# A change to a kernel

A Trainium2 kernel in Tile. Each change is traced through the code before it is run; then its result is given, and at the end why.

## The inputs

From the reference program:

~~~python
D_MODEL = 1024
BATCH = 1
SEQ = 512
DEPTH = 1
GRID_W = 64
D_MIX = D_MODEL
EPS = 1e-6
CONV_W = 256
CONV_K = 3
NA_HEADS = 4
NA_DH = 64
NA_W = NA_HEADS * NA_DH
NA_KH = 8
NA_KW = 16
GDN_HEADS = 4
GDN_DK = 128
GDN_DV = 128
GDN_W = GDN_HEADS * GDN_DV
GDN_CONV_K = 3
GDN_CHUNK = 64
GDN_QKV = 2 * GDN_HEADS * GDN_DK + GDN_W
IN_SPLITS = (CONV_W, CONV_W, CONV_W, NA_W, NA_W, NA_W, GDN_QKV, GDN_W, 2 * GDN_HEADS, 2 * GDN_HEADS)
D_IN = 3 * CONV_W + 3 * NA_W + GDN_QKV + GDN_W + 4 * GDN_HEADS
N_GROUPS = 4
EXPERTS_PER_GROUP = 8
N_EXPERTS = N_GROUPS * EXPERTS_PER_GROUP
TOP_K = 2
D_EXPERT = 512
MOE_BLOCK = 256
CHUNK = 64
HEAD_DIM = 64
N_HEADS_FOX = 8
N_HEADS_CHUNK = 8
WIDTH_FOX = N_HEADS_FOX * HEAD_DIM
WIDTH_CHUNK = N_HEADS_CHUNK * HEAD_DIM
LEFT_CHUNKS = 8
BAND_CHUNKS = LEFT_CHUNKS + 1
REL_CLIP = 128
Q_BLOCK = 128
D_FF = 2816
CONV_WIDTH = 3
LN_EPS = 1e-5
N_MOD = 6
PROJ_COLS = sum(PROJ_SIZES)
_drawn_inputs = setup_inputs
def setup_inputs(seed=0):
    out = dict(first_inputs(seed))
    for name, value in second_inputs(seed + 1).items():
        if name != "x":
            out[name + "_2"] = value
    return out
def setup_inputs(seed=0):
    import zlib
    import numpy as np
    out = dict(_drawn_inputs(seed))
    spreads = {}
    factors = {'norm_mix_w': 4.857,
     'norm_ffn_w': 15.078,
     'na_rpb': 50.373,
     'gdn_a_log': 2.99,
     'gdn_norm_w': 41.841,
     'router_group_b': 64.0,
     'router_expert_b': 64.0,
     'rel_bias_2': 5.837,
     'conv_b_2': 8.0,
     'b_ada_2': 6.537,
     'ln1_b_2': 5.416,
     'ln2_b_2': 5.681}
    for name, (base, spread) in spreads.items():
        noise = np.random.default_rng([zlib.crc32(name.encode()), seed]).standard_normal(out[name].shape)
        drawn = base * np.exp(spread * noise) if base else spread * noise
        out[name] = __import__('jax').numpy.asarray(drawn.astype(out[name].dtype))
    for name, factor in factors.items():
        out[name] = (out[name] * factor).astype(out[name].dtype)
    return out
~~~

## The kernel

This version passes the check below. Parts that the changes do not touch are left out, as marked.

~~~python
import math
from contextlib import ExitStack, contextmanager
import concourse.bass as bass
import concourse.tile as tile
from concourse import bass_utils, mybir
from concourse._compat import with_exitstack
F32 = mybir.dt.float32
F32R = mybir.dt.float32r
BF16 = mybir.dt.bfloat16
I32 = mybir.dt.int32
AF = mybir.ActivationFunctionType
OP = mybir.AluOpType
AX = mybir.AxisListType
P = 128
T = 512
D = 1024
KT = D // P
NTT = T // P
NEG = -1.0e30
CAP = 64
NE = 32
NS, NS2, NS3 = 3, 5, 2
XLAG = 2
NPRE = 4
NOV = 2
# ... lines 26 to 42 stand in the diff
WB = 4
LEAD = 12.0
LA = 4
AE = (0, 0, 1, 1)
QB, PTB, NCB = 12, 4, 4
NR = T // CAP - 1
# ... lines 49 to 58 left out
def order_tiles(spec):
    c, out = {}, []
    for ch in spec:
        i = c[ch] = c.get(ch, -1) + 1
        out.append(("g", "kqv".index(ch), i) if ch in "kqv" else ("c", i // 3, i % 3) if ch == "c" else (ch, i, 0))
    return out
TILES = order_tiles(ORD)
_COLS = {}
# ... lines 67 to 73 stand in the diff
_ROWS = {}
_n = 0
for _name, _w in (("dtb", 8), ("alog", 8), ("rbias", 36), ("bf", 8), ("iota", 32), ("e512", 32)):
    _ROWS[_name] = (_n, _n + _w)
    _n += _w
NROW = _n
_CM = {n: i for i, n in enumerate(("LT", "GT", "LE", "GE", "L16", "L32", "L64"))}
NCM = len(_CM)
class Plan:
    def __init__(self):
        self.st, self.now, self.at = [], 0.0, {}
    def add(self, prio, gen, after=0.0):
        self.st.append([prio, len(self.st), self.now + after, gen, ()])
        self.st.sort(key=lambda s: s[:2])
    def done(self, name, after=0.0):
        self.at[name] = self.now + after
    def run(self):
        while self.st:
            best, soon = None, 1e9
            for s in self.st:
                if any(n not in self.at for n in s[4]):
                    continue
                r = max([s[2]] + [self.at[n] for n in s[4]])
                if r <= self.now:
                    best = s
                    break
                soon = min(soon, r)
            if best is None:
                assert soon < 1e9, [(s[0], s[4]) for s in self.st]
                self.now = soon
                continue
            c = next(best[3], None)
            if c is None:
                self.st.remove(best)
            elif isinstance(c[0], str):
                best[4], best[2] = c, self.now
            else:
                self.now += c[0]
                best[2], best[4] = self.now + c[1], ()
def run_all(*gens):
    for g in gens:
        for _ in g:
            pass
@with_exitstack
def kernel_body(ctx: ExitStack, tc: tile.TileContext, a: dict, out, dbg=None, stop=99):
    nc = tc.nc
    PSUM = bass.MemoryType.PSUM
    def open_pool(name, stack=None, **kw):
        s = ExitStack() if stack is None else stack
        return s, s.enter_context(tc.tile_pool(name=name, bufs=1, reuse_waits="tile", **kw))
    const = ctx.enter_context(tc.tile_pool(name="const", bufs=1))
    stream = ctx.enter_context(tc.tile_pool(name="stream", bufs=NS))
    ps = ctx.enter_context(tc.tile_pool(name="ps", bufs=8, space=PSUM))
    small = ctx.enter_context(tc.tile_pool(name="small", bufs=3))
    dpool = ctx.enter_context(tc.tile_pool(name="rows_dram", bufs=1, space=bass.MemoryType.DRAM))
    uid = [0]
    def nm(s):
        uid[0] += 1
        return f"{s}_{uid[0]}"
    def bank():
        return ps.tile([P, 512], F32, tag="b", name=nm("b"))
    def wtile(src, pool=None, tag="ws"):
        kw = {"xs": {"bufs": 2}, "kg": {"bufs": 1}, "we": {"bufs": NE4}}.get(tag, {})
        t = (pool or stream).tile([P, 2048], F32, tag=tag, name=nm(tag), **kw)
        n = 1
        for x in src.shape[1:]:
            n *= x
        v = t[:, :n]
        if len(src.shape) == 4:
            v = v.rearrange("p (a b c) -> p a b c", a=src.shape[1], b=src.shape[2])
        elif len(src.shape) == 3:
            v = v.rearrange("p (a b) -> p a b", a=src.shape[1])
        nc.sync.dma_start(v, src)
        return v
    def mm(o, l, r, start, stop):
        nc.tensor.matmul(o, l, r, start=start, stop=stop)
    def stt(o, i0, s, i1, op0, op1, **kw):
        return nc.vector.scalar_tensor_tensor(o, i0, s, i1, op0=op0, op1=op1, **kw)
    def tt(o, i0, i1, op, eng=None):
        (eng or nc.vector).tensor_tensor(o, i0, i1, op)
    def ts_(o, i0, s1, s2, op0, op1=None, eng=None):
        if op1 is None:
            (eng or nc.vector).tensor_scalar(o, i0, s1, None, op0=op0)
        else:
            (eng or nc.vector).tensor_scalar(o, i0, s1, s2, op0=op0, op1=op1)
    def f32v(x):
        return x.bitcast(F32)
    ENG = (mybir.EngineType.PE, mybir.EngineType.DVE, mybir.EngineType.Activation)
# ... lines 162 to 165 left out
    def in_order(chain=True, ENG=ENG):
        traced = nc.cur_bb.bb.instructions
        last = traced[-1]
        yield
        n = next(k for k in reversed(range(len(traced))) if traced[k] is last) + 1
        prev = {}
        for i in reversed(traced[:n]):
            if i.engine in ENG and i.engine not in prev:
                prev[i.engine] = i
                if len(prev) == len(ENG):
                    break
        for i in traced[n:]:
            if i.engine in ENG:
                if i.engine in prev:
                    order(i, prev[i.engine])
                if chain:
                    prev[i.engine] = i
# ... lines 183 to 188 left out
    ident = const.tile([P, P], F32, name="ident")
    ones = const.tile([P, P], F32, name="ones")
# ... lines 191 to 195 left out
    def col(n, i=None, w=1):
        s, e = _COLS[n]
        return cols[:, s:e] if i is None else cols[:, s + i:s + i + w]
# ... lines 199 to 206 left out
    def row_dram(colv, n, pool, scale=1.0):
        tp = bank()
        nc.tensor.transpose(tp[0:n, 0:colv.shape[0]], colv, ident)
        t = pool.tile([n, P], F32, name=nm("rt"))
# ... lines 211 to 247 left out
    def square(pool, t):
        s_ = pool.tile([P, T], F32, tag="sq", name=nm("sq"), bufs=3)
# ... lines 250 to 260 left out
        for _ in range(3):
# ... lines 262 to 264 left out
    def split(hi, lo, src, leng=None):
        nc.scalar.copy(hi, src)
        tt(lo, src, f32v(hi), OP.subtract, leng)
    class Act:
        def __init__(self, pool, n, tag, bufs):
            self.hi, self.lo = [], []
            for _ in range(n):
                self.hi.append(pool.tile([P, T], F32R, tag=tag, name=nm(tag), bufs=bufs))
                self.lo.append(pool.tile([P, T], F32R, tag=tag, name=nm(tag), bufs=bufs))
    def wsplit(pool, src, shape, bufs, leng=None):
# ... lines 275 to 302 left out
        nc.scalar.activation(t1, t1, AF.Exp, scale=-1.0)
# ... lines 304 to 314 left out
    def c2(name, shape=(P, T), dt=F32):
        return CN.tile(list(shape), dt, tag="t2", name=nm(name), bufs=8)
    def c4(name, shape, dt=F32R):
        return c4p[1].tile(list(shape), dt, tag="w4", name=nm(name), bufs=2 * NW)
    def csplit(src, shape, leng=None):
# ... lines 320 to 325 left out
        nc.scalar.activation(t, x, AF.Tanh, scale=0.5)
# ... lines 327 to 336 left out
    def ada(pool, wname, mod, b, w=None):
        w = wtile(a[wname][b]) if w is None else w
        for j in range(2):
            sc = pool.tile([P, D], BF16, tag="adascr", name=nm("adascr"))
# ... lines 341 to 362 left out
        def tile(shape, dt, tag=None, name=None, bufs=None):
            return ht(tag or name, dt)
# ... lines 365 to 375 left out
    def begin_front():
# ... lines 377 to 413 left out
        rs = small.tile([P, NTT], F32, tag="rs", name=nm("rs"), bufs=2)
# ... lines 415 to 475 left out
            ada_next.append((wn_, md, b, wtile(a[wn_][b]) if wn_ != "c2" else None))
# ... lines 477 to 479 left out
        for _ in range(n):
# ... lines 481 to 496 left out
    def nat_out():
# ... lines 498 to 506 left out
        for jp in range(2):
            nv = ht("nv").rearrange("p (j f) -> p j f", j=2)
            for i in range(2):
                src = nvd[:, 16 * (2 * jp + i):16 * (2 * jp + i) + 16, :].rearrange("r c f -> c r f")
# ... lines 511 to 537 left out
        nc.scalar.activation(o, src, AF.Copy, scale=taps[1])
# ... lines 539 to 547 left out
    def post_nqk(i, o):
        t = na["qk"[i % 2]][i // 2] = c2("nqk")
        nc.scalar.activation(t.rearrange("p (c r) -> p r c", r=8), o.rearrange("p (r c) -> p r c", r=8), AF.Copy,
                             scale=(1.0 if i % 2 else 0.125))
# ... lines 552 to 558 left out
    def post_kqv2(kind, h, cv):
# ... lines 560 to 574 left out
        sc = 1.0 if kind == 0 else float(P)
# ... lines 576 to 599 left out
    def na_units():
# ... lines 601 to 603 left out
        def finish(x):
# ... lines 605 to 613 left out
            for t in range(t0, t1 + 1):
                d_, s_ = PT[t][:, (i - first[t]) * P:(i - first[t] + 1) * P], tp[:, (t - t0) * P:(t - t0 + 1) * P]
# ... lines 616 to 637 left out
        for h in range(4):
# ... lines 639 to 641 left out
            PT = [ht("PT") for _ in range(4)]
# ... lines 643 to 681 left out
    def prep(h):
        C = hs[h]
# ... lines 684 to 718 left out
        X = F1.tile([64, 16, 16], F32, tag="Xb", name=nm("Xb"), bufs=1)
# ... lines 720 to 728 left out
        XT = F1.tile([64, 16, 16], F32, tag="XbT", name=nm("XbT"), bufs=1)
# ... lines 730 to 745 left out
    def levels(h):
        C = hs[h]
        for n in ("L16", "L32", "L64"):
            bt = []
            for d in range(2):
# ... lines 751 to 753 left out
                BT = ht4("BT")
# ... lines 755 to 757 left out
            for d in range(2):
                X, XT, BT = C["X"][d], C["XT"][d], bt[d]
# ... lines 760 to 770 left out
                    nc.tensor.transpose(o[:, c * P:(c + 1) * P], C["X"][d][:, c], ident)
# ... lines 772 to 776 left out
    def scan(h):
        C = hs[h]
        Y = C["Y"]
        yield from need("v%d" % h)
        oN = ht4("oN")
        S = [None, None]
# ... lines 783 to 816 left out
                    Sn = F1.tile([P, P], F32, tag="S%d" % d, name=nm("S"), bufs=2)
# ... lines 818 to 854 left out
    def chain(*gs):
        for g_ in gs:
            yield from g_
# ... lines 858 to 918 left out
    def na_all():
        yield from need("m%d" % ORD.rindex("n"))
        yield 0.0, 2.0
        for _ in na_units():
            yield 1.5, L_NA
    with in_order(False, (mybir.EngineType.SP,)):
# ... lines 925 to 928 left out
        plan.run()
# ... lines 930 to 935 left out
    moe = ExitStack()
    stream2 = moe.enter_context(tc.tile_pool(name="stream2", bufs=NS2, reuse_waits="tile"))
    moe, M = open_pool("moe", moe)
# ... lines 939 to 942 left out
    class C2:
        @staticmethod
        def tile(shape, dt, tag=None, name=None, bufs=None):
            return c2(tag or name, shape, dt)
# ... lines 947 to 964 stand in the diff
    m0, M0 = open_pool("moe0")
    wr = M0.tile([P, KT, 64], F32, name="wr")
    nc.sync.dma_start(wr, a["w_r"])
    msk = M0.tile([P, P], F32, name="msk")
    nc.sync.dma_start(msk, a["cmat"][:, 1, :])
    codes = M0.tile([P, NR + 2, NE], F32, name="codes")
    nc.sync.dma_start(codes.rearrange("p r e -> p (r e)"), a["codes"].broadcast_to([P, (NR + 2) * NE]))
    xt = [M.tile([P, 4, T], F32, tag="xs", name=nm("xt"), bufs=2) for _ in range(2)]
# ... lines 973 to 975 left out
    xb = big.rearrange("p a b -> p (a b)").rearrange("p (j f) -> p j f", j=NTT)
    xsum = RunSum(C2, KT)
# ... lines 978 to 983 left out
    def x1_turn(m):
        tp = bank()
        for j in range(NTT):
            nc.tensor.transpose(tp[:, j * P:(j + 1) * P], xt[m][:, j * P:(j + 1) * P], ident)
        for jp in range(2):
            src = tp[:, jp * 256:jp * 256 + 256].rearrange("p (j f) -> p j f", j=2)
            d_ = xb[:, 2 * jp:2 * jp + 2, m * P:(m + 1) * P]
            if jp or m >= KT - XLAG:
# ... lines 992 to 997 stand in the diff
                w = st["wo"] if m == 0 else wtile(a["w_outT"][m // 2])
            wh, wl = wo_ahead.pop(0) if wo_ahead else csplit(w[:, m % 2], [P, KT, P])
            o = proj_T(wh, wl, yA, KT, KO)
            stt(xt[m], o, mods[:, 16 + m:17 + m], xt[m], OP.mult, OP.add)
            xsum.add(square(C2, xt[m]))
        if m == 0:
            with in_order(False):
                sel = M0.tile([P, 36], F32, name="sel")
                tt(sel, ident[:, 0:36], ident[:, 64:100], OP.add)
                stt(ab[:, 8:16], mods[:, 32:40], 1.0, col("nffn"), OP.add, OP.mult)
                pc = bank()
                for k in NT8:
                    mm(pc[:, 0:36], mods[:, 24 + k:25 + k].to_broadcast([P, P]), wr[:, k, 0:36], k == 0, k == KT - 1)
                lg0 = M0.tile([P, 36], F32, name="lg0")
                tt(lg0, pc[:, 0:36], row("rbias"), OP.add)
                tt(wr, wr, ab[:, 8:16][:, :, None].to_broadcast([P, KT, 64]), OP.mult)
                nc.sync.dma_start(G2, row_dram(mods[:, 40:48], 8, C2).broadcast_to([P, D]))
        if m >= XLAG:
# ... lines 1016 to 1021 stand in the diff
        for m in range(KT - XLAG, KT):
            x1_turn(m)
        dump("x1n", xb)
        m0.close()
        moe.close()
        ya.close()
# ... lines 1028 to 1033 stand in the diff
    for j in range(NTT):
        mm(pt[:, j * 36:(j + 1) * 36], pls[:, j * P:(j + 1) * P], sel, True, True)
    lg = M0.tile([P, NTT, 36], F32, name="lg")
    tt(lg, pt[:, :144].rearrange("p (j e) -> p j e", j=NTT), rs[:, :, None].to_broadcast([P, NTT, 36]), OP.mult)
# ... lines 1038 to 1043 stand in the diff
    def bcl(x, w):
        return x.to_broadcast([P, NTT, w])
    def first_max(vals, w, mx, oh):
        nc.vector.tensor_reduce(mx[:, :, 0], vals, axis=AX.X, op=OP.max)
        t = s3("fm", w)
        idx = s3("ix")
        io = row("iota")[:, None, :w].to_broadcast([P, NTT, w])
        tt(t, vals, bcl(mx, w), OP.is_lt)
        stt(t, t, 1000.0, io, OP.mult, OP.add)
        nc.vector.tensor_reduce(idx[:, :, 0], t, axis=AX.X, op=OP.min)
        tt(oh, io, bcl(idx, w), OP.is_equal)
# ... lines 1055 to 1059 left out
    ts_(pen, og, 1.0, -NEG, OP.subtract, OP.mult)
    tt(el.rearrange("p j (q e) -> p (j q) e", q=4), lg[:, :, 4:36].rearrange("p j (q e) -> p j q e", q=4),
       pen.rearrange("p j q -> p (j q)")[:, :, None].to_broadcast([P, NTT * 4, 8]), OP.add)
# ... lines 1063 to 1067 left out
    Ab = M0.tile([P, NTT, 32], BF16, name="Ab")
    tt(Ab, A1, A2, OP.add)
    ltb = M0.tile([P, P], BF16, name="ltb")
    nc.vector.tensor_copy(ltb, msk)
    onb = M0.tile([P, P], BF16, name="onb")
    nc.vector.tensor_copy(onb, ones)
# ... lines 1074 to 1080 left out
    key = s3("key", 32)
    tt(key, pr_[:, :128].rearrange("p (j e) -> p j e", j=NTT),
       row("e512")[:, None, :].to_broadcast([P, NTT, 32]), OP.add)
    for i, A in enumerate((A1, A2)):
        t = s3("kt", 32)
# ... lines 1086 to 1152 stand in the diff
        nc.gpsimd.indirect_dma_start(out=yd[:, :], out_offset=bass.IndirectOffsetOnAxis(ap=ri[:np_, h:h + 1], axis=0),
                                     in_=Y[:np_], in_offset=None, bounds_check=2 * T - 1, oob_is_err=False)
    seq, nis = list(WSEQ), [0]
# ... lines 1156 to 1163 stand in the diff
        if c != "x":
            seq.append(c)
        pool, tag = {"s": (stream, "ws"), "t": (stream2, "ws2"), "u": (st3[0], "ws3"), "x": (M, "xs"), "k": (M, "kg"),
                     "e": (EX, "we")}[c]
        return wtile(src, pool, tag)
    def wexp(src):
        return ahead.pop(0) if ahead else issue(src)
# ... lines 1171 to 1175 left out
    def order_w(us_):
        for i, u in enumerate(us_):
            for q in range(2):
                yield from wreq(u, q)
            if i:
                yield from wreq(us_[i - 1], 2)
        yield from wreq(us_[-1], 2)
    def static(e):
        return lambda: [[a[n][e, q] for q in range(2)] for n in ("ew1", "ew3", "ew2")]
# ... lines 1185 to 1193 stand in the diff
        nc.vector.tensor_reduce(pg[:, :, 0], eg4, axis=AX.X, op=OP.add)
        nc.vector.reciprocal(pg, pg)
        gt = M.tile([P, 2, NTT], F32, name="gt")
        ex = s3("ex")
        tt(ex, m2, m1, OP.subtract)
# ... lines 1199 to 1202 left out
        tt(gt[:, 0, :], pg[:, :, 0], dn[:, :, 0], OP.mult)
        tt(gt[:, 1, :], gt[:, 0, :], ex[:, :, 0], OP.mult)
        dump("K", K)
        dump("gt", gt)
    def expert(xs, sl, u, wexp=wexp):
        n = sl.stop - sl.start
        r = [slice(0, n), slice(P - n, P)]
        b = [bank(), bank()]
        for kh in range(2):
            w1, w3 = [wexp(x) for x in wreq(u, kh)]
            for i in range(4):
                k = 4 * kh + i
                mm(b[0][r[0], :], xs[:, k, sl], w1[:, i, :], k == 0, k == KT - 1)
                mm(b[1][r[1], :], xs[:, k, sl], w3[:, i, :], k == 0, k == KT - 1)
            if kh == 0:
                yield
        s_, g_ = c2("sil", (n, 512)), c2("ge", (n, 512))
        nc.scalar.activation(s_, b[0][r[0], :], AF.Silu)
        tt(g_, s_, b[1][r[1], :], OP.mult)
        yield
        tp = bank()
        for k in range(4):
            nc.tensor.transpose(tp[:, k * n:(k + 1) * n], g_[:, k * P:(k + 1) * P], ident[0:n, 0:n])
        gT = c2("gT", (P, 4 * n)).rearrange("p (k s) -> p k s", k=4)
        nc.scalar.copy(gT.rearrange("p k s -> p (k s)"), tp[:, :4 * n])
        yield
        b = [bank(), bank()]
        w2s = wreq(u, 2)
        for kh in range(2):
            w2 = wexp(w2s[kh])
            for i in range(2):
                k = 2 * kh + i
                for q in range(2):
                    mm(b[q][r[q], :], gT[:, k, :], w2[:, i, q * 512:(q + 1) * 512], k == 0, k == 3)
        yield [b[q][r[q], :] for q in range(2)]
# ... lines 1238 to 1248 stand in the diff
            tt(Y[r, f_], b[q], G2[r, f_], OP.mult)
    def evac_y(b, Yh, Yl, gsl, r, leng):
        for q in range(2):
            y, f_ = c2("y")[r], slice(q * 512, (q + 1) * 512)
            stt(y, b[q], gsl[r], G2[r, f_], OP.mult, OP.mult)
            split(Yh[r, f_], Yl[r, f_], y, leng)
    def scatter(Yh, Yl, S, js=range(NTT)):
        for j in js:
            for q in range(2):
                f_ = slice(q * 512, (q + 1) * 512)
                b = bank()
                mm(b, S[:, j * P:(j + 1) * P], Yh[:, f_], True, False)
                mm(b, S[:, j * P:(j + 1) * P], Yl[:, f_], False, True)
                tt(xb[:, j, f_], xb[:, j, f_], b, OP.add)
# ... lines 1263 to 1265 left out
                            max_val=NE - 1, engines=(mybir.EngineType.SP,))
        return [[a[n][bass.ds(ev, 1), q].rearrange("o p a b -> (o p) a b") for q in range(2)]
                for n in ("ew1", "ew3", "ew2")]
    late = []
    def results(u, b):
# ... lines 1271 to 1279 stand in the diff
        if "Y" not in ps_:
            ps_["Y"] = out_tile()
        evac(b, ps_["Y"], r)
        if r.stop == P:
            send(ps_["Y"], made[ps_["grp"]][2]["ri"], ps_["h"])
# ... lines 1285 to 1293 stand in the diff
            h(0)
            x = expert(u["xs"](), u["sl"], u)
            next(x)
            h(1)
            if prev:
                next(prev[1])
            h(2)
            next(x)
            h(3)
            if prev:
                results(prev[0], next(prev[1]))
                if "after" in prev[0]:
                    prev[0]["after"]()
            prev = u, x
        end(prev)
    def listing():
        with tc.issue_after(last[0].ins):
            cntf = M0.tile([P, NE], F32, name="cntf")
            nc.vector.tensor_copy(cntf, pr_[:, 128:160])
            ones_r = M0.tile([P, NR * NE], F32, name="ones_r")
            nc.vector.memset(ones_r, 1.0)
            where = M0.tile([P, NR + 2, NE], F32, name="where")
            fl = M0.tile([P, NR, NE], F32, name="fl")
            for r in range(NR):
                ts_(fl[:, r, :], cntf, float(CAP * (r + 1)), None, OP.is_gt)
            two, one, nt, no = [M0.tile([P, NE], F32, name="l%d" % i) for i in range(4)]
# ... lines 1320 to 1326 left out
            ts_(nt, nt, -2.0, float(NSG + 2 * NOV + 1), OP.mult, OP.add)
            tt(nt, nt, two, OP.mult)
            ex1 = M0.tile([P, NE], F32, name="ex1")
            ts_(ex1, no, -float(NSG + 1), 0.0, OP.add, OP.max)
# ... lines 1331 to 1333 left out
            ts_(ex1, where[:, 0, :], float(NSG), None, OP.is_gt)
            stt(where[:, 1, :], where[:, 0, :], 1.0, ex1, OP.add, OP.mult)
            tt(fl[:, 0, :], fl[:, 0, :], two, OP.subtract)
            flf = fl.rearrange("p r e -> p (r e)")
            run = M0.tile([P, NR * NE], F32, name="run")
            nc.vector.tensor_tensor_scan(run, ones_r, flf, 0.0, OP.mult, OP.add)
            stt(where[:, 2:, :].rearrange("p r e -> p (r e)"), run, float(NB), flf, OP.add, OP.mult)
            entc = M0.tile([P, 1], F32, name="entc")
            wf_ = where.rearrange("p r e -> p (r e)")
            stt(wf_, wf_, col("pos1"), codes.rearrange("p r e -> p (r e)"), OP.is_equal, OP.mult, accum_out=entc)
            nc.vector.tensor_copy(olist, bc_rows(entc, 1)[:, :P])
            oef = M0.tile([P, P], F32, name="oef")
# ... lines 1346 to 1380 stand in the diff
                evac(next(x), Y, slice(0, CAP))
                send(Y, ix["ri"], 0, CAP)
    groups = [[{"w": static(e), "n": CAP} for e in range(NPRE)]]
    for p0 in seq_g:
        g_ = []
        for p in range(p0, min(p0 + 4, NB)):
            if p < NSG:
                g_.append({"w": lambda p=p: dyn(p), "n": CAP})
# ... lines 1389 to 1411 stand in the diff
        at = 0
        pairs = [{"grp": n, "h": h} for h in range(2)]
        for i, u in enumerate(g_):
            u["xs"] = lambda n=n: made[n][0]
# ... lines 1416 to 1429 stand in the diff
            t = EX.tile([P, 2048], F32, tag="we", name=nm("yb"), bufs=NE4).rearrange("p (i f) -> p i f", i=2)
            nc.gpsimd.dma_start(t, yd.rearrange("(i j p) f -> j p i f", i=2, j=NTT)[j])
            ts.append(t)
        yield
        for j in range(NTT):
            for i in range(2):
# ... lines 1436 to 1463 stand in the diff
        nc.sync.dma_start(t, a[n].broadcast_to([P, D]))
        return t
    def mrow(pool, c, n):
        t = pool.tile([P, D], F32, name=nm(n))
        for i in range(2):
            nc.scalar.copy(t[:, i * 512:(i + 1) * 512], bc_rows(c[:, 4 * i:4 * i + 4]))
        return t
    def sc1(n, bufs=4):
        return small.tile([P, 1], F32, tag=n, name=nm(n), bufs=bufs)
# ... lines 1473 to 1475 left out
    def turned(act, us, A, B, pool, j0=0, share=9):
        n = len(us) * P
        w_ = slice(j0 * P, j0 * P + n)
        for k in NT8:
            tp = bank()[:, :n]
            for j, u in enumerate(us):
                nc.tensor.transpose(tp[:, j * P:(j + 1) * P], u[:, k * P:(k + 1) * P], ident)
            t = pool.tile([P, n], F32, tag="ntmp", name=nm("ntmp"), bufs=3)
            nc.scalar.activation(act.hi[k][:, w_], tp, AF.Identity, scale=A[:, k:k + 1], bias=B[:, k:k + 1])
            ts_(t, tp, A[:, k:k + 1], B[:, k:k + 1], OP.mult, OP.add)
            tt(act.lo[k][:, w_], t, f32v(act.hi[k][:, w_]), OP.subtract, None if k % share == share - 1 else nc.gpsimd)
# ... lines 1487 to 1489 left out
    if stop <= 4:
        run_all(scatter(*late.pop()))
        dump("x2n", xb)
# ... lines 1493 to 1520 left out
    def scaled(j):
        nmu, v, _ = sums[j]
# ... lines 1523 to 1528 left out
    NG = 8
    wcnt, w2ahead = [0], {}
    def w2_split(i):
        if i % 2 == 0:
            st["w2"] = wtile(a["w_in2T"][i // 2])
        wcnt[0] += 1
        return wsplit(B2, st["w2"][:, i % 2], (KT, P), WB, nc.gpsimd if wcnt[0] % 3 == 0 else None)
    def tile_T(i):
        wh, wl = w2ahead.pop(i, None) or w2_split(i)
        return proj_T(wh, wl, hB, KT)
    v1w = []
    v1p = [[bank() for _ in range(2)] for _ in range(2)]
    def v1_split(hf, w, leng):
        for kp in range(4):
            wh = YA.tile([P, 2, 256], F32R, tag="yA", name=nm("v1"), bufs=16)
            wl = YA.tile([P, 2, 256], F32R, tag="yA", name=nm("v1"), bufs=16)
            split(wh, wl, w[:, 2 * kp:2 * kp + 2], leng)
            v1w.append((wh, wl))
            yield
    def v1_mm(js):
        for hf in range(2):
            for k in NT8:
                wh, wl = [x[:, k % 2] for x in v1w[4 * hf + k // 2]]
                for j in js:
                    t = slice(j * P, (j + 1) * P)
                    for n, (x_, w_) in enumerate(((hB.hi, wh), (hB.lo, wh), (hB.hi, wl))):
                        nc.tensor.matmul(v1p[hf][j // 2][:, j % 2 * 256:j % 2 * 256 + 256], x_[k][:, t], w_,
                                         start=k == 0 and n == 0 and j % 2 == 0, stop=k == KT - 1 and n == 2,
                                         skip_group_check=True)
                if k % 2:
# ... lines 1559 to 1566 stand in the diff
        dram = b2.enter_context(tc.tile_pool(name="dram", bufs=1, space=bass.MemoryType.DRAM))
        x2d = dram.tile([P, NTT, D], F32, name="x2d")
        lf = B2.tile([P, NTT, 8], F32, name="lf")
        cum = B2.tile([P, NTT, 8], F32, name="cum")
        bx, BX = open_pool("BX")
        tr_ = {}
        def get(c):
            if c not in tr_:
                if c in "ABD":
                    tr_[c] = v1_mm({"A": [0], "B": [1], "D": [2, 3]}[c])
# ... lines 1577 to 1580 left out
        for c in SEQ1.split():
            if len(c) == 2:
                {"S": lambda t: run_all(scatter(*last2, [t])), "B": begin, "M": moments, "R": root, "C": scaled}[c[0]](int(c[1]))
            elif c == "s":
                next(s_, None)
# ... lines 1586 to 1588 left out
            else:
                next(get(c), None)
        assert all(next(g_, 0) == 0 for g_ in tr_.values())
    nc.scalar.activation(rx, rx, AF.Sqrt)
# ... lines 1593 to 1606 left out
    def proj_v(br):
# ... lines 1608 to 1614 left out
        for hf in range(2):
            wv = wtile(a["w_v2"][br, hf])
# ... lines 1617 to 1688 left out
    def attention():
# ... lines 1690 to 1716 left out
        for br in (1, 0):
            q = qkv[br]
            for hp in range(4):
                nb, PT = [], []
                for hh in range(2):
                    h = 2 * hp + hh
                    n_ = BA.tile([P, T], F32, tag="ncb", name=nm("ncb"), bufs=NCB)
                    if br == 0:
                        r_ = q["cum"].rearrange("o (j h p) -> o h j p", j=NTT, p=P)[:, h]
# ... lines 1726 to 1729 left out
                    PT.append(BA.tile([P, 1280], F32, tag="PT", name=nm("PT"), bufs=PTB))
# ... lines 1731 to 1763 left out
        for i, _ in enumerate(main):
# ... lines 1765 to 1817 left out
    def mm_tok(o, act, k, j, wh, wl, first, last_):
        s_ = slice(j * P, (j + 1) * P)
# ... lines 1820 to 1823 left out
        t = pool.tile([P, 512], F32, tag="gt", name=nm("gt"), bufs=2)
# ... lines 1825 to 1875 left out
    def up_half(w, o, pair):
        s_ = slice(256 * pair, 256 * pair + 256)
# ... lines 1878 to 1939 left out
    def gf_tile():
        ngf[0] += 1
        if ngf[0] % (16 + NG) < 16:
            return B2.tile([P, T], F32R, tag="hB", name=nm("gf"), bufs=16)
        return B2.tile([P, T], F32R, tag="gate", name=nm("gf"), bufs=NG)
# ... lines 1945 to 1998 left out
    with in_order():
        for j in range(NTT):
            for i, wh, wl in ws:
                mm_tok(o[j], gf, i, j, wh, wl, False, i == NH - 1)
            y = xb[:, j, halves[1]]
            stt(y, o[j], 1.0, y, OP.mult, OP.add, accum_out=s2[:, j, 1:2])
            nmu, v = spread(B6, xb[:, j], [s2[:, j, i:i + 1] for i in range(2)])
            t = B6.tile([P, D], F32, tag="un", name=nm("un"), bufs=2)
            stt(t, xb[:, j], nmu, lng, OP.add, OP.mult)
            root_(v)
            nc.vector.reciprocal(v, v)
            for h_ in halves:
                stt(xb[:, j, h_], t[:, h_], v, lnb[:, h_], OP.mult, OP.add)
                nc.sync.dma_start(out[j][:, h_], xb[:, j, h_])
    b2.close()
def layout(i):
    import numpy as np
    f = np.float32
    A = lambda n: np.asarray(i[n])
    def ftile(w):
        k, n = w.shape
        return w.reshape(k // P, P, n // P, P).transpose(2, 1, 0, 3)
    def slab(t, n=2):
        m = t.shape[0]
        return t.reshape(m // n, n, *t.shape[1:]).transpose(0, 2, 1, 3, 4)
    def fcol(v):
        return v.reshape(-1, P).T
    r = {}
    r["xT"] = A("x")[0].T.reshape(KT, P, T).transpose(1, 0, 2)
    keyc = (np.arange(P) // 64 * 512 + np.arange(P) % 64)[:, None]
    cv = {"c": fcol(A("c")[0]), "c2": fcol(A("c_2")[0]), "nmix": fcol(A("norm_mix_w")[0]),
          "nffn": fcol(A("norm_ffn_w")[0]), "bada": fcol(A("b_ada")[0]), "bada2": fcol(A("b_ada_2")[0]),
# ... lines 2031 to 2037 stand in the diff
          "iota": np.arange(32).astype(f),
          "e512": (512 * np.arange(32)).astype(f)}
    r["pat"] = (np.arange(256) // 64 * 512 + np.arange(256) % 64).astype(f)[None]
    r["codes"] = (512 * np.arange(NE)[None] + CAP * np.array([0, 1] + list(range(1, NR + 1)))[:, None]).astype(f).reshape(1, -1)
    r["rows"] = np.concatenate([rv[n] for n in _ROWS])[None]
    r["tokr"] = np.arange(1, T + 1).astype(f)[None]
    pi, ji = np.arange(P)[:, None], np.arange(P)[None, :]
    x_ = pi ^ ji
    mats = [pi == ji, pi < ji, pi > ji, pi <= ji, pi >= ji] + [(x_ >= s) & (x_ < 2 * s) & (pi > ji) for s in (16, 32, 64)]
    r["cmat"] = np.stack(mats, axis=1).astype(f)
    r["eye"] = np.broadcast_to(np.eye(16, dtype=f), (64, 16, 16))
    for n, w, c in (("wada", "w_ada", "c"), ("wada2", "w_ada_2", "c_2")):
        t = A(w)[0].T.reshape(48, P, D)
        if n == "wada":
            t = t[[i for k in range(8) for i in (k, 8 + k)] + list(range(16, 48))]
        r[n] = t.reshape(24, 2, P, D).transpose(0, 2, 1, 3)
    r["crow"], r["crow2"] = A("c"), A("c_2")
    w = A("w_in")[0]
    CB, CC, CX, NQ, NK, NV, GQ, GK, GV, GZ, GA = 0, 256, 512, 768, 1024, 1280, 1536, 2048, 2560, 3072, 3584
    r["w_nv"] = w[:, NV:NV + 256].reshape(KT, P, 256).transpose(1, 0, 2)
    r["w_gab"] = w[:, GA:GA + 16].reshape(KT, P, 16).transpose(1, 0, 2)
    st = {"n": lambda i, _: (NQ, NK)[i % 2] + 128 * (i // 2), "g": lambda k, h: (GK, GQ, GV)[k] + 128 * h,
          "c": lambda j, w_: (CC, CX, CB)[w_] + 128 * j, "z": lambda h, _: GZ + 128 * h}
    starts = [st[t](x, y) for t, x, y in TILES]
    r["w_inT"] = slab(ftile(np.concatenate([w[:, s:s + P] for s in starts], axis=1)))
    r["w_outT"] = slab(ftile(A("w_out")[0]))
    rpb = A("na_rpb")[0]
    cidx = np.arange(64)
# ... lines 2066 to 2118 left out
~~~

## The check

Each version is built for the chip and then run in the instruction-level simulator with its race detector on. The run must end, and the outputs must be finite and agree with the reference within bounds. A version can fail by a data race, a semaphore race, a deadlock, NaN or inf, wrong values, a read of memory that it has not written, or a refusal by the build. The simulator fills memory that was never written with NaN and refuses most reads of bytes that still belong to an earlier tile. Tile gives a tile its slot at its first write; tiles of one tag take their slots in the order in which the code first writes them, while other ready work may be reordered; a deadlock over slots is found when the kernel is built.

## Change 1, to the kernel above

~~~diff
--- before.py
+++ after.py
@@ -26,17 +26,14 @@
 NSG = NE - NPRE - NOV
 NB = NSG + 2 * NOV
 seq_g = [0, 4, NSG - 2, 8, NSG + 2, 12, 16, 20]
-NLOOP = 6
-LASTP = 22
 NE4 = 4
-NLATE = 28
-WSEQ = "tttttkxssseeee"
-U_AT = (15, 16)
-PLAN_F = {0: [(0, 0, 0, 0), (0, 1, 1, 0), (1, 1, 1, 1), (1, 1, 1, 1)],
-          4: [(1, 0, 1, 0), (0, 0, 0, 0), (1, 1, 1, 1), (1, 1, 1, 1)],
+NLATE = 38
+WSEQ = "tttttkssseeee"
+ONEHOT = 3
+PLAN_F = {4: [(1, 0, 1, 0), (0, 0, 0, 0), (1, 1, 1, 1), (1, 1, 1, 1)],
           3: [(1, 0, 1, 0), (1, 1, 1, 1), (1, 1, 1, 1)],
           1: [(1, 1, 0, 4)]}
-SEQ1 = ("S0 B0 S1 M0 B1 R0 S2 M1 C0 B2 R1 S3 M2 C1 B3 R2 " + "a " * 9 + "M3 C2 R3 C3 s s s s " + "A b " * 9 + "B d " * 9 +
+SEQ1 = ("S0 B0 S1 M0 B1 R0 S2 M1 C0 s s B2 R1 S3 M2 C1 s s B3 R2 " + "a " * 9 + "M3 C2 R3 C3 s s s s " + "A b " * 9 + "B d " * 9 +
         "w " + "D " * 9)
 W2A = (8, 9, 10)
 SHARE = 3
@@ -67,7 +64,7 @@
 _n = 0
 for _name, _w in (("c", 8), ("c2", 8), ("nmix", 8), ("nffn", 8), ("bada", 48), ("bada2", 48), ("conva", 6),
                   ("gconv", 36), ("gnorm", 1),
-                  ("cw2", 132), ("cb2", 44), ("keycol", 2), ("pos1", 1)):
+                  ("cw2", 132), ("cb2", 44), ("keycol", 2), ("pos1", 1), ("rt", 24)):
     _COLS[_name] = (_n, _n + _w)
     _n += _w
 NCOL = _n
@@ -947,18 +944,12 @@
     K = M.tile([P, 2, NTT], F32, name="K")
     ud = dpool.tile([T, D], F32, name="ud")
     yd = dpool.tile([2 * T, D], F32, name="yd")
-    rt = M.tile([P, NTT, 2, 2], F32R, name="rt")
-    rtg = M.tile([P, NTT, 2, 4], F32R, name="rtg")
+    rt = M.tile([P, NTT, 2, 9], BF16, name="rt")
     tokr = M.tile([P, T], F32, name="tokr")
     nc.sync.dma_start(tokr, a["tokr"].broadcast_to([P, T]))
-    for j in range(NTT):
-        for r_ in (rt, rtg):
-            for i in range(2):
-                ts_(r_[:, j, i, 0:1], col("pos1"), float(P * j), None, OP.add)
-                ts_(r_[:, j, i, 1:2], col("pos1"), 0.0, float(T * i), OP.mult, OP.add)
+    nc.scalar.copy(rt[:, :, :, 0:3], col("rt").rearrange("p (j i n) -> p j i n", j=NTT, i=2))
     olist = M.tile([P, P], F32, name="olist")
     oint = M.tile([P, 2, P], I32, name="oint")
-    kco = M.tile([P, NB // 2], F32, name="kco")
     G2 = M.tile([P, D], F32, name="G2")
     pat = M.tile([P, 256], F32, name="pat")
     nc.sync.dma_start(pat, a["pat"].broadcast_to([P, 256]))
@@ -992,6 +983,8 @@
                 nc.scalar.copy(d_, src)
             else:
                 nc.vector.tensor_copy(d_, src)
+    def rows_out(m0_, m1_):
+        nc.sync.dma_start(ud.rearrange("(j p) f -> p j f", p=P)[:, :, m0_ * P:m1_ * P], xb[:, :, m0_ * P:m1_ * P])
     for m in range(KT + XLAG):
         if m < KT:
             if m % 2 == 0:
@@ -1016,6 +1009,8 @@
             x1_route(m - XLAG)
             if m < KT:
                 x1_turn(m - XLAG)
+                if m == KT - 1:
+                    rows_out(0, KT - XLAG)
     rs = small.tile([P, NTT], F32, tag="rs", name=nm("rs"), bufs=2)
     rsqrt(rs, xsum.cols(), 1.0 / D, 1e-6)
     if stop <= 2:
@@ -1028,6 +1023,12 @@
         c4p[0].close()
         cmn.close()
         return
+    def parts(n, x):
+        r_ = small.tile([P, NTT, 2], F32, tag="prt", name=nm("prt"))
+        for i in range(3):
+            nc.gpsimd.tensor_copy(rt[:, :, :, n + i], r_ if i else x)
+            if i < 2:
+                tt(r_, r_ if i else x, rt[:, :, :, n + i], OP.subtract, nc.gpsimd)
     pls = c2("pls")
     nc.scalar.copy(pls, pl)
     pt = bank()
@@ -1038,6 +1039,8 @@
     tt(lg, lg, lg0[:, None, :].to_broadcast([P, NTT, 36]), OP.add)
     for m in range(KT - XLAG, KT):
         x1_turn(m)
+    rows_out(KT - XLAG, KT)
+    parts(3, rs[:, :, None].to_broadcast([P, NTT, 2]))
     dump("lg", lg)
     def s3(n, w=1, pool=M0):
         return pool.tile([P, NTT, w], F32, name=nm(n))
@@ -1086,67 +1089,65 @@
         tt(t, key, A, OP.mult)
         nc.vector.tensor_reduce(K[:, i, :], t, axis=AX.X, op=OP.add)
     def group(p0):
-        sl = M.tile([P, 256], F32, tag="slots", name=nm("slots"), bufs=1)
+        sl = c2("slots", (P, 256))
         tt(sl.rearrange("p (b s) -> p b s", b=4), olist[:, p0:p0 + 4][:, :, None].to_broadcast([P, 4, CAP]),
            pat[:, None, 0:CAP].to_broadcast([P, 4, CAP]), OP.add)
-        return make_xs(sl, 1 if p0 == NSG + 2 else 2, rtg if p0 == seq_g[-1] else rt)
+        return make_xs(sl, 1 if p0 == NSG + 2 else 2)
     ya.close()
     c4p[0].close()
     ex_, EX = open_pool("ex", side="right")
     xg = [EX.tile([P, D], F32, name="xg%d" % h) for h in range(2)]
     for h in range(2):
         nc.gpsimd.memset(xg[h], 0.0)
-    y_first = [EX.tile([P, D], F32, tag="y", name=nm("y"), bufs=2)]
-    for j in range(NTT):
-        for i in range(2):
-            f_ = slice(i * 512, (i + 1) * 512)
-            u = c2("xr")
-            nc.scalar.activation(u, xb[:, j, f_], AF.Copy, scale=rs[:, j:j + 1])
-            nc.scalar.dma_start(ud[j * P:(j + 1) * P, f_], u)
+    oh_ = [EX.tile([P, NTT, 256], BF16, name="oh%d" % i) for i in range(2)]
     def evac_x(o, b, m):
         A, B = ab[:, 8 + m:9 + m], mods[:, 24 + m:25 + m]
         if m % 2:
             nc.scalar.activation(o, b, AF.Identity, scale=A, bias=B)
         else:
             ts_(o, b, A, B, OP.mult, OP.add)
-    def make_xs(slots, nh=2, r_=None, np_=P):
+    def make_xs(slots, nh=2, n=9, np_=P):
         xs = M.tile([P, KT, 256], F32, tag="xs", name=nm("xs"), bufs=2)
         ix = {}
-        return xs, fill_xs(slots, xs, nh, r_ or rt, np_, ix), ix
+        return xs, fill_xs(slots, xs, nh, n, np_, ix), ix
     last = [None]
-    def fill_xs(slots, xs, nh, r_, np_, ix):
+    def fill_xs(slots, xs, nh, n, np_, ix):
         w = nh * P
-        oh = [EX.tile([P, NTT, 256], F32R, tag="oh", name=nm("oh"), bufs=2) for _ in range(2)]
         for j in range(NTT):
             for i in range(2):
-                ts_(oh[i][:, j, :w], slots[:, :w], K[:, i, j:j + 1], None, OP.is_equal)
+                ts_(oh_[i][:, j, :w], slots[:, :w], K[:, i, j:j + 1], None, OP.is_equal)
         yield
-        n = r_.shape[3]
         b = bank()[:, :2 * n].rearrange("p (h n) -> p h n", h=2)
         for h in range(nh):
             for j in range(NTT):
                 for i in range(2):
-                    mm(b[:, h], oh[i][:, j, h * P:(h + 1) * P], r_[:, j, i], j == 0 and i == 0, j == NTT - 1 and i == 1)
-        sc = small.tile([P, 2, n], F32, tag="sc", name=nm("sc"), bufs=2)
+                    mm(b[:, h], oh_[i][:, j, h * P:(h + 1) * P], rt[:, j, i, :n], j == 0 and i == 0, j == NTT - 1 and i == 1)
+        sc = small.tile([P, 3, 2], F32, tag="sc", name=nm("sc"))
         e = small.tile([P, 2], F32, tag="se", name=nm("se"), bufs=2)
         gi = small.tile([P, 2], I32, tag="gi", name=nm("gi"), bufs=2)
         ri = M.tile([P, 2], I32, tag="ri", name=nm("ri"), bufs=3)
-        nc.vector.tensor_copy(sc[:, :nh], b[:, :nh])
-        ts_(e[:, :nh], sc[:, :nh, 0], 0.0, 4096.0, OP.is_equal, OP.mult)
-        stt(gi[:, :nh], sc[:, :nh, 0], -1.0, e[:, :nh], OP.add, OP.add)
-        tt(e[:, :nh], e[:, :nh], sc[:, :nh, 1], OP.add)
-        last[0] = stt(ri[:, :nh], sc[:, :nh, 0], -1.0, e[:, :nh], OP.add, OP.add)
-        ix["ri"], ix["sc"] = ri, sc
+        dg = M.tile([P, 2, P], F32, tag="dg", name=nm("dg"), bufs=1)
+        nc.vector.tensor_reduce(sc[:, 0, :nh], b[:, :nh, 0:2], axis=AX.X, op=OP.add)
+        ts_(e[:, :nh], sc[:, 0, :nh], 0.0, 4096.0, OP.is_equal, OP.mult)
+        stt(gi[:, :nh], sc[:, 0, :nh], -1.0, e[:, :nh], OP.add, OP.add)
         for h in range(nh):
             nc.gpsimd.indirect_dma_start(out=xg[h][:np_], out_offset=None, in_=ud[:, :],
                                          in_offset=bass.IndirectOffsetOnAxis(ap=gi[:np_, h:h + 1], axis=0),
                                          bounds_check=T - 1, oob_is_err=False)
+        nc.vector.tensor_reduce(sc[:, 1, :nh], b[:, :nh, 3:6], axis=AX.X, op=OP.add)
+        for h in range(nh):
+            ts_(dg[:, h], ident, sc[:, 1, h:h + 1], None, OP.mult)
+        tt(e[:, :nh], e[:, :nh], b[:, :nh, 2], OP.add)
+        last[0] = stt(ri[:, :nh], sc[:, 0, :nh], -1.0, e[:, :nh], OP.add, OP.add)
+        if n > 6:
+            nc.vector.tensor_reduce(sc[:, 2, :nh], b[:, :nh, 6:9], axis=AX.X, op=OP.add)
+        ix["ri"], ix["sc"] = ri, sc
         yield
         for m in NT8:
             b = bank()[:, :256]
             w = (nh - 1) * P + np_
             for h in range(nh):
-                nc.tensor.transpose(b[:, h * P:h * P + np_], xg[h][:np_, m * P:(m + 1) * P], ident[:np_, :np_])
+                mm(b[:, h * P:h * P + np_], xg[h][:np_, m * P:(m + 1) * P], dg[:np_, h, :np_], True, True)
             evac_x(xs[:, m, :w], b[:, :w], m)
             yield
     def send(Y, ri, h, np_=P):
@@ -1156,8 +1157,6 @@
     ahead, st3 = [], [None]
     def issue(src, skip=""):
         nis[0] += 1
-        if nis[0] in U_AT:
-            seq.insert(0, "u")
         skip += "e" if nis[0] > 6 * NE - NLATE else ""
         i = next(i for i, c in enumerate(seq) if c not in skip)
         c = seq.pop(i)
@@ -1185,9 +1184,10 @@
     wq = order_w([{"w": static(e)} for e in range(NPRE)])
     for _ in WSEQ:
         ahead.append(issue(next(wq)))
-    xs, fill0, ix = make_xs(pat)
-    for _ in range(6):
-        next(fill0)
+    xl = M.tile([P, KT, 256], F32, tag="xs", name="xl", bufs=2)
+    made = {0: make_xs(pat, n=6)}
+    next(made[0][1])
+    next(made[0][1])
     with tc.issue_after(last[0].ins):
         tt(eg4, gl, bcl(gmx, 4), OP.subtract)
         nc.scalar.activation(eg4, eg4, AF.Exp)
@@ -1238,11 +1238,9 @@
     def slot_side(sc):
         S = c2("S", dt=F32R)
         ts_(S, tokr, sc[:, 0:1], None, OP.is_equal)
-        gsl = small.tile([P, 1], F32, tag="gsl", name=nm("gsl"))
-        tt(gsl, sc[:, 2:3], sc[:, 3:4], OP.add)
-        return S, gsl
+        return S, sc[:, 2:3]
     def out_tile():
-        return y_first.pop() if y_first else EX.tile([P, D], F32, tag="y", name=nm("y"), bufs=2)
+        return EX.tile([P, D], F32, tag="y", name=nm("y"), bufs=3)
     def evac(b, Y, r):
         for q in range(2):
             f_ = slice(q * 512, (q + 1) * 512)
@@ -1271,9 +1269,9 @@
         ps_, r = u["pair"], u["rows"]
         if u["last"]:
             if "Y" not in ps_:
-                ps_["S"], ps_["Y"] = slot_side(made[ps_["grp"]][2]["sc"][:, ps_["h"]]), \
-                    [EX.tile([P, D], F32R, tag="y" if ps_["h"] else "oh", name=nm("Yp"), bufs=2) for _ in range(2)]
-            evac_y(b, *ps_["Y"], ps_["S"][1], r, None if ps_["h"] else nc.gpsimd)
+                ps_["S"], ps_["Y"] = slot_side(made[ps_["grp"]][2]["sc"][:, :, ps_["h"]]), \
+                    [EX.tile([P, D], F32R, tag="y", name=nm("Yp"), bufs=3) for _ in range(2)]
+            evac_y(b, *ps_["Y"], ps_["S"][1], r, nc.gpsimd if u["last"] < ONEHOT else None)
             if r.stop == P:
                 late.append((*ps_["Y"], ps_["S"][0]))
             return
@@ -1285,9 +1283,8 @@
     def run(us_):
         prev = None
         def end(p):
-            if p[0]["last"]:
-                nc.scalar.activation(small.tile([P, 1], F32, tag="warm", name=nm("warm")), ones[:, 0:1], AF.Sqrt)
             next(p[1])
+            nc.scalar.activation(small.tile([P, 1], F32, tag="warm", name=nm("warm")), ones[:, 0:1], AF.Sqrt)
             results(p[0], next(p[1]))
         for u in us_:
             h = u.get("hook", lambda i: None)
@@ -1346,35 +1343,25 @@
             ts_(oef, olist, 1.0 / 512, -0.5 + 1.0 / 1024, OP.mult, OP.add)
             nc.vector.tensor_copy(oint[:, 0, :], oef)
             ts_(oint[:, 1, 0:1], run[:, NR * NE - 1:NR * NE], float(NB), None, OP.add)
-            for i in range(2):
-                r = slice(CAP * i, CAP * i + CAP)
-                ts_(kco[r], olist[r, 0:NB].rearrange("p (n i) -> p i n", i=2)[:, i], col("keycol", 0)[r], -512.0 * i,
-                    OP.add, OP.add)
             dump("olist", olist)
             dump("oint", oint[:, 0, :])
     def rows_():
         listing()
         m0.close()
         st3[0] = moe.enter_context(tc.tile_pool(name="stream3", bufs=NS3, reuse_waits="tile"))
-        for i in range(2):
-            g_ = small.tile([P, NTT], F32, tag="gr", name=nm("gr"))
-            nc.scalar.copy(rtg[:, :, i, 2], gt[:, i, :])
-            tt(g_, gt[:, i, :], f32v(rtg[:, :, i, 2]), OP.subtract)
-            nc.vector.tensor_copy(rtg[:, :, i, 3], g_)
-    def beyond(nxt_us):
-        for src, _ in zip(order_w(nxt_us), range(len(WSEQ) - 1)):
-            ahead.append(issue(src, "u"))
+        parts(6, gt.rearrange("p i j -> p j i"))
+    def beyond():
         if a.get("_over", True):
             nov = nc.values_load(oint[0:1, 1, 0:1], min_val=NB, max_val=NB + 2 * T // CAP - 1)
             with tc.For_i(NB, nov, 1) as it:
                 u = {"w": dyn(it)}
                 kb = small.tile([P, 1], F32, tag="gsl", name=nm("kb"))
                 nc.vector.tensor_copy(kb, olist[:, bass.ds(it, 1)])
-                sl = M.tile([P, 256], F32, tag="slots", name=nm("sl"), bufs=1)
+                sl = c2("sl", (P, 256))
                 ts_(sl, pat, kb, None, OP.add)
-                xo, fill, ix = make_xs(sl, 1, None, CAP)
-                run_all(fill)
-                x = expert(xo, slice(0, CAP), u, lambda src: wtile(src, st3[0], "ws3"))
+                ix = {}
+                run_all(fill_xs(sl, xl, 1, 9, CAP, ix))
+                x = expert(xl, slice(0, CAP), u, lambda src: wtile(src, st3[0], "ws3"))
                 for _ in range(3):
                     next(x)
                 Y = out_tile()
@@ -1389,23 +1376,15 @@
             elif (p - NSG) % 2 == 0:
                 g_.append({"w": lambda p=p: dyn(p), "n": P})
         groups.append(g_)
-    made = {0: (xs, fill0, ix)}
     def hook(g_, i):
         def steps(q):
-            if g_ == 0 and i == 0:
-                if q == 2:
-                    run_all(made[0][1])
-                if q == 3:
-                    rows_()
-                return
             if i == 0 and q == 1:
                 run_all(made[g_][1])
             k = g_ + 1
-            n = PLAN_F[len(groups[g_]) if g_ else 0][i][q]
-            if k < len(groups) and n:
+            if k < len(groups):
                 if k not in made:
                     made[k] = group(seq_g[k - 1])
-                for _ in range(n):
+                for _ in range(PLAN_F[len(groups[g_])][i][q]):
                     next(made[k][1], None)
         return steps
     for n, g_ in enumerate(groups):
@@ -1416,14 +1395,16 @@
             u["sl"] = slice(at, at + u["n"])
             u["rows"] = slice(at % P, at % P + u["n"])
             u["pair"] = pairs[at // P]
-            u["last"] = n == len(groups) - 1
             u["hook"] = hook(n, i)
             at += u["n"]
+    flat_us = [u for g_ in groups for u in g_]
+    for i, u in enumerate(flat_us):
+        u["last"] = max(0, (i - (len(flat_us) - 2 * ONEHOT)) // 2 + 1)
     def zero_rows():
         z = out_tile()
         nc.gpsimd.memset(z, 0.0)
-        for h in range(2):
-            send(z, made[len(groups) - 1][2]["ri"], h)
+        for u in flat_us[-2 * ONEHOT::2]:
+            send(z, made[u["pair"]["grp"]][2]["ri"], u["pair"]["h"])
     def come_back():
         ts = []
         for j in range(NTT):
@@ -1436,28 +1417,27 @@
                 stt(xb[:, j], ts[j][:, i], gt[:, i, j:j + 1], xb[:, j], OP.mult, OP.add)
             yield
     back = come_back()
-    def last_hook(i):
+    def last_hook(i, h):
         def steps(q):
-            if i == 0 and q == 1:
-                run_all(made[len(groups) - 1][1])
-            if i == 2 and q > 1 or i == 3 and q < 2:
+            h(q)
+            if i == 2 and q > 2 or i == 3 and q < 3:
                 next(back)
-            if i == 3:
+            if i % 2:
                 if not q:
                     st["S"] = scatter(*late.pop())
                 next(st["S"])
         return steps
-    flat_us = [u for g_ in groups for u in g_]
-    n0 = sum(len(g_) for g_ in groups[:1 + NLOOP])
     for i in range(4):
-        flat_us[i - 4]["hook"] = last_hook(i)
+        flat_us[i - 4]["hook"] = last_hook(i, flat_us[i - 4]["hook"])
+    flat_us[-8]["after"] = zero_rows
+    flat_us[-7]["after"] = lambda: next(back)
+    rows_()
+    run_all(made[0][1])
+    beyond()
+    seq[:0] = "x" + "u" * NS3
+    M.tile([P, KT, 256], F32, tag="xs", name="xl2", bufs=2)
     with in_order():
-        run(flat_us[:n0])
-    beyond(flat_us[n0:])
-    flat_us[-7]["after"] = zero_rows
-    flat_us[-5]["after"] = lambda: next(back)
-    with in_order():
-        run(flat_us[n0:])
+        run(flat_us)
     run_all(back)
     def drow(pool, n):
         t = pool.tile([P, D], F32, name=nm(n))
@@ -1559,8 +1539,7 @@
                     yield
     with in_order():
         wv = [wtile(a["w_v2"][1, hf]) for hf in range(2)]
-        run_all(v1_split(0, wv[0], nc.gpsimd))
-        s_ = v1_split(1, wv[1], None)
+        s_ = chain(v1_split(0, wv[0], nc.gpsimd), v1_split(1, wv[1], None))
         moe.close()
         b2, B2 = open_pool("B2")
         hB = Act(B2, KT, "hB", 16)
@@ -2031,7 +2010,11 @@
           "conva": fcol(A("conv_a_w")[0].reshape(-1)), "gconv": fcol(A("gdn_conv_w")[0].reshape(-1)),
           "gnorm": fcol(A("gdn_norm_w")[0]), "cw2": fcol(A("conv_w_2")[0].reshape(-1)),
           "cb2": fcol(A("conv_b_2")[0]), "keycol": np.concatenate([keyc, keyc + 1024], axis=1).astype(f),
-          "pos1": (np.arange(P) + 1.0).astype(f)[:, None]}
+          "pos1": (np.arange(P) + 1.0).astype(f)[:, None],
+          "rt": np.stack([np.arange(1, T + 1).reshape(NTT, 1, P).repeat(2, 1) // 256 * 256,
+                          np.arange(1, T + 1).reshape(NTT, 1, P).repeat(2, 1) % 256,
+                          np.array([0, T])[None, :, None] + np.zeros((NTT, 2, P))],
+                         axis=-1).transpose(2, 0, 1, 3).reshape(P, 24).astype(f)}
     r["cols"] = np.concatenate([cv[n] for n in _COLS], axis=1)
     rv = {"dtb": A("gdn_dt_bias")[0].reshape(-1), "alog": A("gdn_a_log")[0].reshape(-1),
           "rbias": np.concatenate([A("router_group_b")[0], A("router_expert_b")[0]]), "bf": A("b_f_2")[0],
~~~

### Trace

1. The hunks, in order.
- Constants: `WSEQ` loses its "x" (13 letters). `U_AT`, `NLOOP` and `PLAN_F[0]` go. `ONEHOT = 3`, `NLATE = 38`.
- `_COLS` gains "rt", 24 wide.
- `rt` becomes BF16 [P,4,2,9]; `rtg` and `kco` go.
- `rows_out` stores raw `xb` to `ud` on the sync queue.
- `parts` splits fp32 into three bf16 columns on GpSimd.
- `group` takes its slots from `c2`. `oh_` is two static BF16 tiles.
- `fill_xs` has 9 columns, `sc` [P,3,2] and a tile `dg` (bufs=1); a matmul by `dg` replaces the transpose.
- `issue` loses the "u" insertion. `xl` (tag "xs") is added, and `made[0]` gets two steps.
- `slot_side`, `out_tile` (tag "y", bufs=3), `results` and `end` change.
- `listing` loses `kco`; `rows_` calls `parts(6, ...)`; `beyond` uses `xl` and prefetches nothing.
- `hook`, `last`, `zero_rows` and `last_hook` change. `beyond()` moves before all units, followed by `seq[:0] = "x" + "u" * NS3`, an `xl2` tile and one `run(flat_us)`.
- `v1_split(0)` goes into a chain. `layout` adds "rt".

2. Table "rt". The stack is (4,2,128,3), transposed to (128,4,2,3) and reshaped to (128,24). Values are 0/256/512, 0..255 and 0/512, all exact in bf16. Token 512 gives 512 + 0. `tensor_reduce(sc[:, 0, :nh], b[:, :nh, 0:2])` restores token+1. Closed.

3. Do all bytes of `ud` come from finished `xb`? At m = 7, `x1_turn(5)` has run, so turns 0..5 are done and `rows_out(0, 6)` covers columns 0..767. Turns 6 and 7 come before `rows_out(6, 8)`. Tile tracks the gather of `ud` after both stores. Closed.

4. Does the scale survive? `parts(3, ...)` writes columns 3, 4 and 5: bf16 of x, of the residue, and of the next residue, about 24 bits. The matmul has lhsT `xg[:np_, 128 cols]` and rhs diagonal `dg[:np_, h, :np_]`, output [128, np_]. An empty slot has scale 0 on `xg` data that `memset(xg[h], 0.0)` made finite. The adds read one PSUM input each. GpSimd touches only SBUF in `parts`. Closed.

5. Is `sc[:, 2]` read where n = 6 left it unwritten? Groups have 4,4,4,3,4,1,4,4,4 units, 32 in all. `last` is 1 for units 26,27, then 2 for 28,29 and 3 for 30,31, which are groups 7 and 8, both n = 9. Closed by those indices.

6. Tag "y", three slots, two per one-hot pair. Unit 29's hooks q=0..3 take four steps of the scatter of pair 1 before `results` of unit 28 writes pair 2. The yields inside `scatter` are left out; one per j fits the four calls. `zero_rows` runs after the results of unit 24; `made[8]` got its second step, which sets `ri`, at unit 24 q=2. Nothing fails here.

7. Tag "xs", `bufs=2` in every request. Its users are `xl`, `made[0]` xs, `xl2` (never written), `made[k]` xs, and any weight issued with letter "x" (`"x": (M, "xs")`). `run_all(made[0][1])` writes xs0, giving it slot A. `xl` is written in the loop of `beyond` in slot B and is dead afterwards. Slot A remains live: units 0..3 read xs0.

8. When is letter "x" issued? It now heads `seq` after `beyond()`. The 13 `ahead` entries were issued earlier, and `wexp` is `ahead.pop(0) if ahead else issue(src)`. In `run`, a unit takes kh=0 at its first `next(x)`, kh=1 at its second, and the previous unit's w2 after h(3). The consumption count is:
- u0 kh0: 1-2; u0 kh1: 3-4
- u1 kh0: 5-6; u1 kh1: 7-8; u0 w2: 9-10
- u2 kh0: 11-12; u2 kh1: 13-14

Request 13 (u2, kh1, w1) pops the last entry. Request 14 (u2, kh1, w3) calls `issue`. `nis` is then 14, below 6*32-38 = 154, so nothing is skipped and c = "x". That w3 tile needs an "xs" slot.

9. Is slot B free then? `made[1]` is filled by `PLAN_F[4]` during group 0. Unit 0 is (1,0,1,0): one-hots at q=0, gather at q=2. Unit 1 is (0,0,0,0). Unit 2 is (1,1,1,1): h(0) runs m=0, whose `evac_x(xs[:, m, :w], ...)` is the first write of xs1. It precedes request 14 by three hooks, so xs1 takes B and holds it until units 4..7 have read it.

10. Could slot A be released for the weight? xs0 is released after its last reader. The matmul `mm(b[1][r[1], :], xs[:, k, sl], w3[:, i, :], ...)` for unit 2, kh=1 reads xs0 columns 128..191 and that very w3. It cannot start before the DMA fills w3; the DMA cannot take a slot before the matmul has released xs0. Unit 3 reads xs0 later still.

11. Can a reorder help? First writes of one tag keep code order, so xs1 is ahead of the weight whatever the schedule. `xl2` has no write and supplies no slot. The left-out lines after `wexp` hold `wreq`, which must return sources; `order_w` and the overflow loop call it too. In the old version "x" was request 7 (u1 kh1), read before xs1's first write at unit 2; the removal from `WSEQ` moved it to 14. The suspicion holds.

12. Remaining places. `dg` and `xg` are rewritten at step 2 of the next group, after `run_all(made[g_])` at q=1 or earlier; with (1,1,0,4) the q=1 `run_all` comes first. "ri": at `made[2]`, the live ones are `made[0]` and `made[1]`, so the overflow's slot is free. Space: `oh` falls from 8 KiB to 4, "y" grows by 4, and `dg` takes what "slots" gave back; no growth of note.

13. Weighing: the values, the `ud` ordering and the one-hot tail close. The "xs" tag needs three live tiles in two slots at unit 2, with a cycle through one matmul, certain on every schedule. The forecast is a slot deadlock, expected when the kernel is built.

Verdict before the run: it deadlocks (chance of passing: 10 in 100).

### Result

The version deadlocked.

~~~text
DeadlockException: Deadlock detected!
Tile xs_1018_4443 (needed by I-4444, InstDMACopy from kernel.py::143) is waiting for a slot of tag 'xs' of pool 'moe' (bufs=2); all of that tag's slots are held by xs_940_4001, xs_991_4304.
Tile we_1069_4676 (needed by I-4677, InstDMACopy from kernel.py::143) is waiting for a slot of tag 'we' of pool 'ex' (bufs=4); all of that tag's slots are held by we_1060_4631, we_1065_4647, we_1066_4653, we_939_3998.
If the tiles on a line above must be live at the same time, raise bufs= for their tag or give some of them another tag.
  line 2097, in kernel: with _tile.TileContext(nc) as tc:
~~~

## Trying a fix

Steps 8 to 10 found it: `xs_1018_4443` is request 14, `xs_940_4001` is xs0 and `xs_991_4304` is xs1. The `we` line follows: `we_939_3998`, request 13, shares request 14's blocked matmuls. The letter "x" must go; no third slot is free.

~~~diff
--- before.py
+++ after.py
@@ -1435,5 +1435,5 @@
     run_all(made[0][1])
     beyond()
-    seq[:0] = "x" + "u" * NS3
+    seq[:0] = "u" * NS3
     M.tile([P, KT, 256], F32, tag="xs", name="xl2", bufs=2)
     with in_order():
~~~

Requests 14 and 15 now take the two "ws3" slots that the overflow loop has finished with, and the later requests cycle through 15 letters. Tag "xs" keeps at most two live tiles, and `we_939_3998` is released by unit 2. No space is added, and the cut at 154 still frees the "we" slots for `come_back`. A second fault in the one-hot tail or the moved overflow loop could have been hidden; that is the main risk. Chance of passing: 80 in 100.

The patched version passed the check.

The pass confirms the xs cycle as the fault; the patched version was not run on a chip. The patch cures it and gives up the one weight tile in tag `xs`; `xl2` stays unused. The words "must go" above are too strong: a later fill of group 1, through a plan for group 0 in `PLAN_F` that `hook` would have to look up, is another place to mend. "shares request 14's blocked matmuls" is inexact: separate matmuls read w1 and w3, alternating.

## Why change 1 failed

The rule that decides the case is Tile's: tiles of one tag are first written in code order, and a slot passes on only after the last use of the tile that holds it. Before the change, letter "x" stood seventh in `WSEQ`, so its weight was read in unit 1 and its slot returned before group 1's first write at unit 2.

On a chip. The build stops while the instructions are being ordered, so no program exists and nothing reaches a chip.

The trace in hindsight. The forecast was right, for the right cause. Steps 8 to 10 decided it, and the patched version, which takes only letter "x" out of `seq`, passed.

Two slips, neither touching the finding. Step 7, "Its users are `xl`, `made[0]` xs, `xl2`", leaves out `xt`, two earlier tiles of the same tag. Step 9, "It precedes request 14 by three hooks": the write is inside h(0), and only h(1) and h(2) follow before the request.

The four yields of `scatter` in step 6 and the place of `wreq` in step 11 rested on left-out lines. The patched version keeps the lines of steps 2 to 6 and 12, and its pass shows no second fault there in the check.

To carry over. When a change moves the first write of a tile among the tiles of its tag, recount which tiles hold the slots at that place and find the last use of each of them. If, for every tile that holds a slot of the tag, that last use cannot happen before the new tile is written, no slot ever passes on.
